# A change to a kernel

A Trainium2 kernel in Tile. Each change is traced through the code before it is run; then its result is given, and at the end why.

## The inputs

From the reference program:

~~~python
D_MODEL = 1024
BATCH = 1
SEQ = 256
DEPTH = 2
N_MEM = 256
RMS_EPS = 1e-6
MAX_POS_OFFSET = 1024
MASK_VALUE = -1e30
SSM_GROUPS = 32
SSM_GROUP_CH = 16
SSM_WIDTH = SSM_GROUPS * SSM_GROUP_CH
SSM_STATE = 64
MLA_HEADS = 8
MLA_Q_RANK = 512
MLA_KV_RANK = 256
MLA_NOPE = 64
MLA_ROPE = 32
MLA_V = 64
MLA_WIDTH = MLA_HEADS * MLA_V
ROPE_THETA = 10000.0
Q_BLOCK = 128
HG_HEADS = 4
HG_DK = 128
HG_DV = 128
HG_WIDTH = HG_HEADS * HG_DK
HG_CHUNK = 64
X_HEADS = 4
X_HEAD_DIM = 128
X_WIDTH = X_HEADS * X_HEAD_DIM
D_FF = -(-(8 * D_MODEL) // (3 * 256)) * 256
N_BRANCH = 3
IN_SPLITS = [SSM_WIDTH, MLA_Q_RANK, MLA_KV_RANK, MLA_ROPE,
             HG_HEADS * HG_DK, HG_HEADS * HG_DK, HG_HEADS * HG_DV, HG_HEADS * HG_DV,
             N_BRANCH * D_MODEL]
D_IN = sum(IN_SPLITS)
HEAD_DIM = 64
SWA_Q_HEADS = 8
SWA_KV_HEADS = 2
WINDOW = 128
BLOCK = 128
DIFF_HEADS = 4
DIFF_QK_DIM = 64
DIFF_V_DIM = 2 * DIFF_QK_DIM
D_FF_2 = ((8 * D_MODEL // 3 + 127) // 128) * 128
EPS = 1e-6
def setup_inputs(seed=0):
    out = dict(first_inputs(seed))
    for name, value in second_inputs(seed + 1).items():
        if name != "x":
            out[name + "_2"] = value
    return out
def setup_inputs(seed=0):
    import zlib
    import numpy as np
    out = dict(_drawn_inputs(seed))
    spreads = {}
    factors = {'ssm_lam_re': 8.0,
     'ssm_lam_im': 2.754,
     'ssm_b_re': 3.882,
     'ssm_b_im': 3.739,
     'ssm_c_re': 3.892,
     'ssm_c_im': 3.839,
     'ssm_log_step': 2.934,
     'mla_q_norm': 6.066,
     'norm_cross': 5.526,
     'norm_mem': 2.714,
     'qn_a_2': 8.0,
     'kn_a_2': 8.0,
     'sink_2': 8.0,
     'qn_b_2': 5.236,
     'kn_b_2': 5.571,
     'lk2_2': 3.676,
     'subln_2': 3.592,
     'g_ffn_2': 3.082,
     'conv_b_2': 4.446}
    for name, (base, spread) in spreads.items():
        noise = np.random.default_rng([zlib.crc32(name.encode()), seed]).standard_normal(out[name].shape)
        drawn = base * np.exp(spread * noise) if base else spread * noise
        out[name] = __import__('jax').numpy.asarray(drawn.astype(out[name].dtype))
    for name, factor in factors.items():
        out[name] = (out[name] * factor).astype(out[name].dtype)
    return out
~~~

## The kernel

This version passes the check below. Parts that the changes do not touch are left out, as marked.

~~~python
import math
import numpy as np
import concourse.bass as bass
import concourse.tile as tile
from concourse import mybir
F32 = mybir.dt.float32
F32R = mybir.dt.float32r
BF16 = mybir.dt.bfloat16
I32 = mybir.dt.int32
AF = mybir.ActivationFunctionType
ALU = mybir.AluOpType
AX = mybir.AxisListType
PSUM = bass.MemoryType.PSUM
MUL, ADD, SUB, MAX, MIN = ALU.mult, ALU.add, ALU.subtract, ALU.max, ALU.min
P = 128
D = 1024
L = 2
# ... lines 18 to 20 left out
PP_S5 = 56
PP_LB = 2 * PP_S5
PP_CV = PP_LB + 8
# ... lines 24 to 30 stand in the diff
    return np.ascontiguousarray(w.transpose(0, 4, 1, 3, 2, 5)).reshape(
        l, n // nc, k // (P * nk), P, nk * nc
    )
def _pairs(w, n):
    l, k, _ = w.shape
    return w.reshape(l, k, 2, n, P).transpose(0, 1, 3, 2, 4).reshape(l, k, 2 * n * P)
def _layout(i):
# ... lines 38 to 81 left out
    o["rows2"] = np.concatenate(
# ... lines 83 to 86 left out
        axis=1,
    )
    pp = np.zeros((P, PP_N), np.float32)
# ... lines 90 to 105 left out
    for k, n in enumerate(("ssm_c_re", "ssm_c_im")):
        bc[:, :, 2 + k] = i[n].transpose(0, 1, 3, 2).reshape(L, 16, P, 16).transpose(0, 2, 1, 3)
    o["bc"] = bc.reshape(L, P, 1024)
    c = np.zeros((P, C_N), np.float32)
    c[:, C_ID : C_ID + P] = np.eye(P)
    c[:, C_T : C_T + P] = np.arange(1, P + 1)
    c[:, C_FREQ : C_FREQ + 16] = np.float32(10000.0) ** (-np.arange(16, dtype=np.float32) / np.float32(16))
# ... lines 113 to 120 stand in the diff
    o["masks"] = np.concatenate(
        [np.eye(P), np.where(b <= a, 0.0, neg), np.where(b >= a, 0.0, neg)], axis=1
    ).astype(np.float32)
    o["lev"] = np.concatenate(
        [((a // h) % 2 == 0) & (b // h == a // h + 1) for h in LEVELS], axis=1
    ).astype(np.float32)
# ... lines 127 to 129 left out
    if TAP is not None and name in TAP:
# ... lines 131 to 138 left out
def two_block_kernel(tc, a, out, stop=None):
    nc = tc.nc
    V, S, T, G = nc.vector, nc.scalar, nc.tensor, nc.gpsimd
    from contextlib import ExitStack
    with ExitStack() as es:
        pool = lambda name, bufs=1, **k: es.enter_context(tc.tile_pool(name=name, bufs=bufs, **k))
# ... lines 145 to 151 stand in the diff
        cnt = [0]
        def nm(s):
            cnt[0] += 1
            return f"{s}_{cnt[0]}"
        def slot(k, shape, dt=F32):
            return slots.tile(shape, dt, name=nm(k), tag=k)
        def small(n, dt=F32):
            return sm.tile([P, n], dt, name=nm("sm"), tag="sm")
        def ax(shape, dt=F32):
            return axp.tile(shape, dt, name=nm("ax"), tag="ax")
        def mm_(shape):
            return mmp.tile(shape, F32, name=nm("mm"), tag="mm")
        def urgent(n=2500):
            return tc.high_priority(offset=n)
        def pe_order():
            return tc.manual_schedule(engines={mybir.EngineType.PE})
        def tt(o, x, y, op):
            V.tensor_tensor(out=o, in0=x, in1=y, op=op)
        def ts(o, x, s1, s2=None, op0=MUL, op1=ADD):
            if s2 is None:
                V.tensor_scalar(out=o, in0=x, scalar1=s1, scalar2=None, op0=op0)
            else:
                V.tensor_scalar(out=o, in0=x, scalar1=s1, scalar2=s2, op0=op0, op1=op1)
        def stt(o, x, s, y, op0, op1):
            V.scalar_tensor_tensor(out=o, in0=x, scalar=s, in1=y, op0=op0, op1=op1)
        def act(o, x, f, **k):
            S.activation(out=o, in_=x, func=f, **k)
        def cp(o, x):
            act(o, x, AF.Copy)
        def bc(ap, n):
# ... lines 182 to 203 stand in the diff
        V.memset(nhalf, -0.5)
        zero = cpool.tile([P, 1], F32, name="zero")
        V.memset(zero, 0.0)
        def tr(o, x_):
            k = x_.shape[0]
            T.transpose(o, x_, ident[0:k, 0:k])
        def grep(r):
            g = np_.tile([P, D], F32, name=nm("g"), tag="g")
            nc.sync.dma_start(out=g, in_=a["gains"][r : r + 1, :].to_broadcast([P, D]))
            return g
        def split(hi, lo, src, scale=None):
# ... lines 215 to 217 left out
            else:
                act(hi, src, AF.Copy, scale=scale)
                stt(lo, src, scale, hi.bitcast(F32), MUL, SUB)
        def wload(src, n):
            with urgent():
                raw = wr.tile([P, n], F32, name=nm("wr"), tag="w")
                nc.sync.dma_start(out=raw, in_=src)
                hi = wh.tile([P, n], F32R, name=nm("wh"), tag="w")
                lo = wl.tile([P, n], F32R, name=nm("wl"), tag="w")
                split(hi, lo, raw)
            return hi, lo
        def mm3(ps, ah, al, bh, bl, start, stop):
            T.matmul(ps, lhsT=ah, rhs=bh, start=start, stop=False)
            T.matmul(ps, lhsT=ah, rhs=bl, start=False, stop=False)
            T.matmul(ps, lhsT=al, rhs=bh, start=False, stop=stop)
        def gemm_a(us, xx, t, ps, first=True, last=True):
            ks = [(u, j) for u in us for j in range(u[3])]
            for q, ((hi, lo, k0, nk, step, col, n), j) in enumerate(ks):
                c0 = j * step + col
                mm3(
                    ps[:, 0:n],
                    xx.hi(k0 + j)[:, t * P : (t + 1) * P], xx.lo(k0 + j)[:, t * P : (t + 1) * P],
                    hi[:, c0 : c0 + n], lo[:, c0 : c0 + n],
                    first and q == 0, last and q == len(ks) - 1,
                )
        def units(src, nk, n):
            return [wload(src[kg], nk * n) + (kg * nk, nk, n, 0, n) for kg in range(src.shape[0])]
        def proj_a(src, nk, n, xx, evac, by_t=False):
            us = units(src, nk, n)
            pss = [mm_([P, 512]) for t in range(2)]
            if by_t:
                for t in range(2):
                    gemm_a(us, xx, t, pss[t])
                    evac(t, pss[t])
                return
            for q, u in enumerate(us):
                for t in range(2):
                    gemm_a([u], xx, t, pss[t], q == 0, q == len(us) - 1)
            with urgent():
                for t in range(2):
                    evac(t, pss[t])
        def proj_b(src, nk, xx, evac):
            us = units(src, nk, 256)
# ... lines 261 to 272 left out
        def rms(src, n, junk, scale=1.0):
            ss = small(1)
            act(junk, src, AF.Square, scale=scale, accum_out=ss)
            return rpow(ss, 1, n)
# ... lines 277 to 281 left out
        def xtile(tagh, tagl, n, w=256):
            hi = slot(tagh, [P, n, w], F32R)
            lo = slot(tagl, [P, n, w], F32R)
            return hi, lo
# ... lines 286 to 291 left out
        def htile():
            hi = hp_.tile([P, 8, 256], F32R, name=nm("hh"), tag="hh")
            lo = hp_.tile([P, 8, 256], F32R, name=nm("hl"), tag="hl")
            return hi, lo
        def trans_split(src, n, hi, lo, k0, t, scale=None):
            for i0 in range(0, n, 4):
                m = min(4, n - i0)
                pt = ax([P, m, P])
                for i in range(m):
                    tr(pt[:, i, :], src[:, (i0 + i) * P : (i0 + i + 1) * P])
                c = slice(k0 + i0, k0 + i0 + m)
                split(hi[:, c, t * P : (t + 1) * P], lo[:, c, t * P : (t + 1) * P], pt, scale)
        def norm_t(src, n, g, hi, lo, t, k0=0):
            xs = sp.tile([P, n], F32, name=nm("xs"), tag="xs")
            rs = rms(src, n, xs)
            stt(xs, src, rs, g, MUL, MUL)
            trans_split(xs, n // P, hi, lo, k0, t)
# ... lines 309 to 317 stand in the diff
        def residual(t, c, ps):
            tt(x[t][:, c * 512 : (c + 1) * 512], x[t][:, c * 512 : (c + 1) * 512], ps, ADD)
        def proj_resid(src, xx, nxt):
# ... lines 321 to 328 left out
        def dexp(y, n, want_m1=False):
            yc, nf, f, p, s = (cpool.tile([P, 16], F32, name=nm("de"), tag=f"de{k}")[:, 0:n] for k in range(5))
# ... lines 331 to 347 left out
            m1 = cpool.tile([P, 16], F32, name=nm("dem"), tag="dem")[:, 0:n]
            tt(m1, p, s_, MUL)
            ts(s, s_, -1.0, None, ADD)
# ... lines 351 to 358 stand in the diff
                stt(ang, nf, -cst, ang, MUL, ADD)
        SIN_S = 6.2831845
        lbe = cpool.tile([P, 8], F32, name="lbe")
        hga, hgc, hgn = (cpool.tile([P, 8], F32, name=f"hg{k}") for k in range(3))
        def hg_bounds():
# ... lines 364 to 369 left out
            sv, rv = small(4), small(4)
# ... lines 371 to 383 left out
        rc = cpool.tile([P, 2, 32], F32, name="rc")
        rs_ = cpool.tile([P, 2, 32], F32, name="rs")
        def rope1_tables():
            pf = small(2)
            V.tensor_copy(pf, pos)
# ... lines 389 to 395 stand in the diff
                act(ab, ang, AF.Abs)
                act(rc[:, t, 0:16], ab, AF.Sin, scale=-1.0, bias=hpi)
                V.tensor_copy(rc[:, t, 16:32], rc[:, t, 0:16])
                ts(rs_[:, t, 0:16], rs_[:, t, 16:32], -1.0)
        hpi = cpool.tile([P, 1], F32, name="hpi")
# ... lines 401 to 406 left out
        def softmax_rows(ps, p, h, scale, smax=None):
# ... lines 408 to 412 left out
            else:
                ts(nb, mx, -scale)
                tt(nb, nb, smax, MIN)
            for k in range(h):
                act(p[:, k, :], ps[:, k, :], AF.Exp, scale=scale, bias=nb[:, k : k + 1], accum_out=sums[:, k : k + 1])
# ... lines 418 to 424 stand in the diff
            y, th = s5t("s5y"), s5t("s5th")
            tt(y, lre, st, MUL)
            tt(th, lim, st, MUL)
            r_, m1 = dexp(y, 16, True)
# ... lines 429 to 435 stand in the diff
            V.tensor_copy(nf, nn)
            tt(phi, phi, nf, SUB)
            ts(phh, phi, 384.0, None, ADD)
            ts(phh, phh, -384.0, None, ADD)
            tt(phl, phi, phh, SUB)
            ts(th, th, 3.1415925, -3.1415925, MIN, MAX)
            sh, sn, cm = s5t("s5sh"), s5t("s5sn"), s5t("s5cm")
# ... lines 443 to 445 left out
            re, im, lr = s5t("s5re"), s5t("s5im"), s5t("s5lr")
# ... lines 447 to 451 left out
            r2 = s5t("s5r2")
# ... lines 453 to 458 left out
            cr, ci = s5t("s5cr"), s5t("s5ci")
            for c, p1, p2, op in ((cr, (re, lre), (im, lim), ADD), (ci, (im, lre), (re, lim), SUB)):
                tt(q1, p1[0], p1[1], MUL)
# ... lines 462 to 473 stand in the diff
                tt(g1, g1, n, SUB)
                tt(g1, g1, g2, ADD)
                ts(g1, g1, 0.5, -0.5, MIN, MAX)
# ... lines 477 to 494 stand in the diff
                    tt(t1, y[0], bc(p1, 16), MUL)
                    tt(t2, y[1], bc(p2, 16), MUL)
                    for g, h in enumerate(halves):
                        if k and sign < 0:
                            stt(o(k, g), t1[h], -1.0, t2[h], MUL, SUB)
                        else:
# ... lines 501 to 508 stand in the diff
            tt(q4, ci, li, MUL)
            tt(q1, q3, q4, SUB)
            tt(q3, cr, li, MUL)
            tt(q4, ci, lr, MUL)
# ... lines 513 to 520 stand in the diff
            tt(q1, q3, q4, SUB)
# ... lines 522 to 542 stand in the diff
                b = 64 * e
                cp(dd[b : b + 64, :, b + 32 : b + 64], pd[b : b + 64])
                cp(dd[b : b + 32, :, b : b + 32], pd[b + 32 : b + 64])
# ... lines 546 to 552 stand in the diff
            for u in range(2):
                def ev(ps):
                    for jm in range(4):
                        for i in range(2):
                            b = 64 * (jm % 2) + 32 * i
                            cp(
                                uv[b : b + 32, 2 * u : 2 * u + 2, jm // 2, :],
                                ps[32 * jm : 32 * jm + 32].rearrange("p q (k i) -> p q k i", i=2)[:, :, :, i],
# ... lines 561 to 583 stand in the diff
                    tt(w[:, :, 1], w[:, :, 1], tm[:, :, 0], SUB)
                    for jj in range(2):
                        rb = r2[:, 2 * p + jj : 2 * p + jj + 1].to_broadcast([P, P])
                        for k in range(2):
                            z = w[:, jj, k, :]
# ... lines 589 to 607 stand in the diff
                act(g, y, AF.Square)
                ts(g, g, 0.044715, 1.0, MUL, ADD)
                tt(g, g, y, MUL)
                act(g, g, AF.Tanh, scale=math.sqrt(2.0 / math.pi))
                stt(y, g, 1.0, y, ADD, MUL)
                yf = sp.tile([P, 2, 256], F32, name=nm("xs"), tag="xs")
# ... lines 614 to 621 left out
                split(yh[:, 2 * hf : 2 * hf + 2, :], yl[:, 2 * hf : 2 * hf + 2, :], yf, 0.5)
            return mkx((yh, yl, 4))
# ... lines 624 to 632 stand in the diff
                norm_t(ps[:, 0:256], 256, rows[:, R1_KV : R1_KV + 256], *kv, t)
                rope_apply(
# ... lines 635 to 642 stand in the diff
            qT = slot("Q", [P, 8, 256])
            kT = slot("K", [P, 8, 256])
            for g in range(2):
# ... lines 646 to 652 stand in the diff
                    for h in range(4):
                        tr(pt[0:96, h, :], q[:, h, :])
                    cp(qT[0:96, 4 * g : 4 * g + 4, t * P : (t + 1) * P], pt[0:96])
                proj_a(a["w_uq"][l, g], 2, 384, qx, ev)
            us = [wload(a["w_ukv"][l, 0, k], 1024) for k in range(2)]
            for i2 in range(2):
                ps = mm_([P, 2, 256])
                with pe_order():
                    for i in range(2):
                        c0 = (2 * i2 + i) * P
# ... lines 663 to 671 left out
            for t in range(2):
# ... lines 673 to 675 left out
                pt = ax([P, P])
# ... lines 677 to 679 left out
        def mla_attn(qkv, oh, ol):
            qT, kT, v = qkv
            scale = 1.0 / math.sqrt(96.0)
            for i in range(4):
# ... lines 684 to 693 left out
                pt = slot("C%d" % (1 + i % 2), [P, 768])
# ... lines 695 to 701 left out
                t0, t1 = ax([P, 2, 256]), ax([P, 2, P])
# ... lines 703 to 712 left out
                for kb in range(2):
                    for e in range(2):
                        h, o = 2 * i + e, ot[64 * e : 64 * e + 64]
                        T.matmul(
                            o if kb == 0 else o[:, P:256], lhsT=v[:, kb, h * 64 : h * 64 + 64],
                            rhs=(q0, q1)[kb][:, e, :], start=(kb == 0), stop=(kb == 1),
# ... lines 719 to 740 stand in the diff
            v, gg = slot("HV", [P, 2, 512]), slot("HG", [P, 2, 512])
            def ev_v(t, ps):
                cp(v[:, t, :], ps)
            def ev_g(t, ps):
                th = sp.tile([P, 512], F32, name=nm("xs"), tag="xs")
                act(th, ps, AF.Tanh, scale=0.5)
                stt(gg[:, t, :], th, 1.0, ps, ADD, MUL)
                gv = gg[:, t, :].rearrange("p (h e) -> p h e", h=4)
                tt(gv, gv, bm(rows[:, R1_G : R1_G + P], 4), MUL)
            proj_a(a["w_hi"][l, 0], 2, 512, xx, ev_v)
            proj_a(a["w_hg"][l, 0], 2, 512, xx, ev_g)
            return v, gg
        def hg_main(front, vg, oh, ol):
            f, kL, qR = front
            v, gg = vg
            st = [slot("ST%d" % b, [P, 4, P]) for b in range(3)]
            def products(b):
                ps = ax([P, 4, P])
                for h in range(4):
                    T.matmul(
                        ps[:, h, :], lhsT=kL[:, h, b * P : (b + 1) * P], rhs=qR[:, h, b * P : (b + 1) * P],
                        start=True, stop=True,
                    )
                return ps
# ... lines 765 to 771 stand in the diff
                kv = kL.rearrange("p a (n w h) -> p (a n) w h", w=2, h=h)
                qv = qR.rearrange("p a (n w h) -> p (a n) w h", w=2, h=h)
                tv = tl.rearrange("p a (n w) -> p (a n) w", w=2)
                nb = 512 // h
                tt(kv[:, :, 0, :], kv[:, :, 0, :], tv[:, :, 1:2].to_broadcast([P, nb, h]), MUL)
                tt(qv[:, :, 1, :], qv[:, :, 1, :], tv[:, :, 0:1].to_broadcast([P, nb, h]), MUL)
                if h < 64:
                    w = 512 // h
                    t2 = tls[:, t0 : t0 + w].rearrange("p (a n) -> p a n", a=4)
                    t0 += w
                    tt(t2.rearrange("p a n -> p (a n)"), tv[:, :, 0], tv[:, :, 1], MUL)
                    tl = t2
# ... lines 784 to 787 left out
            for b in range(2):
# ... lines 789 to 795 left out
                y = sp.tile([P, 4, P], F32, name=nm("xs"), tag="xs")
                ss = small(4)
                for h in range(4):
                    act(y[:, h, :], ps[:, h, :], AF.Square, scale=0.5, accum_out=ss[:, h : h + 1])
                r4 = small(4)
                ts(r4, rpow(ss, 4, P), 0.25)
# ... lines 802 to 827 stand in the diff
                    a["w_gt"][l, 2 * i + c], 2, 512, hx,
                    lambda t, ps: act(g[:, t, :], ps, AF.Tanh, scale=0.5),
                )
                return g
            def branch(i, src, ox, first):
                for c in range(2):
                    g = gates(i, c)
                    def ev(t, ps):
                        m = mm2[t][:, c * 512 : (c + 1) * 512]
                        if first:
                            stt(m, g[:, t, :], 1.0, ps, ADD, MUL)
                        else:
                            stt(g[:, t, :], g[:, t, :], 1.0, ps, ADD, MUL)
                            tt(m, m, g[:, t, :], ADD)
# ... lines 842 to 849 stand in the diff
                for t in range(2):
                    pg, po = mm_([P, 512]), mm_([P, 512])
                    gemm_a(zg, yx, t, pg)
                    gemm_a(zo, yx, t, po)
                    z = sp.tile([P, 512], F32, name=nm("xs"), tag="xs")
                    m = mm2[t][:, c * 512 : (c + 1) * 512]
                    act(z, pg, AF.Tanh, scale=0.5)
                    stt(z, z, 1.0, po, ADD, MUL)
# ... lines 858 to 873 stand in the diff
            cx = nx.X()
            qT, kT, v = slot("UT", [P, 4, 256]), slot("YL", [P, 4, 256]), slot("C2", [P, 2, 512])
            for u in range(2):
                proj_b(a["w_xk"][l, u], 4, mx, lambda ps: cp(kT[:, 2 * u : 2 * u + 2], ps))
# ... lines 878 to 884 stand in the diff
                for t in range(2):
                    s = ax([P, 2, 256])
                    for e in range(2):
                        T.matmul(
# ... lines 889 to 896 left out
                    pt = ax([P, 2, 2, P])
# ... lines 898 to 910 left out
            nf = Norm(6 + l)
            proj_resid(a["w_xo"][l], mkx((oh, ol, 4)), nf)
            return nf
        def ffn(src_gu, src_dn, hx, middle, nxt):
# ... lines 915 to 926 left out
            LAG = 3
# ... lines 928 to 931 left out
                        chunk[j // 4] = xtile(*(("OH", "OL"), ("PH", "PL"), ("HV", "HG"))[k], 4)
# ... lines 933 to 976 left out
        def tables2(l):
            lam0 = 0.8 - 0.6 * math.exp(-0.3 * l)
# ... lines 979 to 987 stand in the diff
            pr = cpool.tile([P, 2, 64], F32, name=nm("lamp"), tag="lamp")
            ls, nlam, nsink = s5t("ls", 2), s5t("nlam", 1), s5t("nsink", 8)
            tt(pr, rows[:, R2_LAM : R2_LAM + 128].rearrange("p (a d) -> p a d", a=2),
               rows[:, R2_LAM + 128 : R2_LAM + 256].rearrange("p (a d) -> p a d", a=2), MUL)
            V.tensor_reduce(out=ls, in_=pr, axis=AX.X, op=ADD)
# ... lines 993 to 997 left out
        def qk_norm_rope(ps, t, h, t1, t2, strided):
# ... lines 999 to 1002 left out
            ss = small(h)
# ... lines 1004 to 1007 left out
            m2 = sp.tile([P, h, 64], F32, name=nm("xs"), tag="xs")
# ... lines 1009 to 1016 left out
        def layer2(l, norm, nxt_ffn, nxt):
# ... lines 1018 to 1024 left out
            def ev(gi, h, dst, strided=False):
                def f(t, ps):
                    m2 = qk_norm_rope(ps[:, 0 : h * 64], t, h, tb[:, gi, 0, t, :], tb[:, gi, 1, t, :], strided)
                    pt = ax([P, h // 2, P])
                    for i in range(h // 2):
                        tr(pt[:, i, :], m2[:, i * P : (i + 1) * P])
                    if len(dst.shape) == 3:
                        cp(dst[:, :, t * P : (t + 1) * P], pt)
                    else:
                        for e in range(2):
                            k = slice(64 * e, 64 * e + 64)
                            cp(dst[k, :, e, t * P : (t + 1) * P], pt[k])
                return f
# ... lines 1038 to 1042 left out
            yah, yal = xtile("OH", "OL", 4)
            ybh, ybl = xtile("PH", "PL", 4)
# ... lines 1045 to 1082 left out
            for h in range(4):
# ... lines 1084 to 1098 left out
                pt = ax([P, 2, 2, P])
# ... lines 1100 to 1114 left out
                ss = small(2)
# ... lines 1116 to 1118 left out
                r2 = small(2)
# ... lines 1120 to 1122 left out
                pt = ax([P, 256])
                for b in range(2):
                    tr(pt[:, b * P : (b + 1) * P], y[:, b, :])
                split(ybh[:, h, :], ybl[:, h, :], pt)
            proj_resid(a["w_out2"][l], mkx((yah, yal, 4), (ybh, ybl, 4)), nxt_ffn)
# ... lines 1128 to 1141 stand in the diff
                return
            if l + 1 < L:
                nx = Norm(l + 1)
                nxt = nx
            else:
                gf = grep(8)
                nx = Norm(9)
                def nxt(t):
                    xs = sp.tile([P, D], F32, name=nm("xs"), tag="xs")
                    rs = rms(x[t], D, xs)
                    stt(x[t], x[t], rs, gf, MUL, MUL)
# ... lines 1153 to 1159 stand in the diff
                return
        for l in range(L):
            nf = Norm(11 + l)
            if l + 1 < L:
                nx2 = Norm(10)
                layer2(l, nx, nf, nx2)
                nx = nx2
# ... lines 1167 to 1184 left out
~~~

## The check

Each version is built for the chip and then run in the instruction-level simulator with its race detector on. The run must end, and the outputs must be finite and agree with the reference within bounds. A version can fail by a data race, a semaphore race, a deadlock, NaN or inf, wrong values, a read of memory that it has not written, or a refusal by the build. The simulator fills memory that was never written with NaN and refuses most reads of bytes that still belong to an earlier tile. Tile gives a tile its slot at its first write; tiles of one tag take their slots in the order in which the code first writes them, while other ready work may be reordered; a deadlock over slots is found when the kernel is built.

## Change 1, to the kernel above

~~~diff
--- before.py
+++ after.py
@@ -24,7 +24,8 @@
 PP_N = PP_CV + 2 * 88
 R1_Q, R1_KV, R1_G, R1_N = 0, 512, 768, 896
 R2_G, R2_SUB, R2_SINK, R2_LAM, R2_N = 0, 256, 384, 392, 648
-C_ID, C_T, C_FREQ, C_CC, C_SS, C_N = 0, 128, 256, 272, 400, 528
+S5_C, S5_D, S5_T, S5_N = 512, 768, 896, 1408
+C_ID, C_T, C_FREQ, C_N = 0, 128, 256, 272
 def _pack(w, nk, nc):
     l, k, n = w.shape
     w = w.reshape(l, k // (P * nk), nk, P, n // nc, nc)
@@ -113,8 +114,9 @@
     inv = np.float32(1.0) / np.float32(10000.0) ** (np.arange(0, 64, 2, dtype=np.float32) / np.float32(64))
     ang = (np.arange(256, dtype=np.float32)[:, None] * inv[None]).astype(np.float64).reshape(2, P, 32)
     cos, sin = np.cos(ang).transpose(1, 0, 2), np.sin(ang).transpose(1, 0, 2)
-    c[:, C_CC : C_CC + 128] = np.concatenate([cos, cos], axis=2).reshape(P, 128)
-    c[:, C_SS : C_SS + 128] = np.concatenate([-sin, sin], axis=2).reshape(P, 128)
+    cc = np.concatenate([cos, cos], axis=2).reshape(P, 128)
+    ss = np.concatenate([-sin, sin], axis=2).reshape(P, 128)
+    o["rope2"] = np.concatenate([cc, ss], axis=1).astype(np.float32)
     o["consts"] = c
     a, b = np.arange(P)[:, None], np.arange(P)[None]
     neg = -1.0e30
@@ -145,7 +147,7 @@
         cpool = pool("const")
         wr, wh, wl = pool("wr", 4), pool("wh", 4), pool("wl", 4)
         xp, hp_, np_, sp = pool("x"), pool("h"), pool("nrep", 1), pool("xs", 2)
-        slots = pool("slots")
+        slots, s5p = pool("slots"), pool("s5p", 2)
         sm = pool("small", 24)
         mmp = pool("mm", 4, space=PSUM)
         axp = pool("ax", 4, space=PSUM)
@@ -182,22 +184,13 @@
             return ap.unsqueeze(2).to_broadcast([ap.shape[0], ap.shape[1], n])
         def bm(ap, n):
             return ap.unsqueeze(1).to_broadcast([ap.shape[0], n, ap.shape[1]])
+        sw = [tc.dram_tile([8, P, S5_N], F32, name=f"sw{l}") for l in range(L)]
         con = cpool.tile([P, C_N], F32, name="con")
-        nc.sync.dma_start(out=con, in_=a["consts"])
         x = [xp.tile([P, D], F32, name=f"x{t}") for t in range(2)]
-        for t in range(2):
-            nc.sync.dma_start(out=x[t], in_=a["x"][t])
+        pp = cpool.tile([P, PP_N], F32, name="pp")
+        pos = cpool.tile([P, 2], I32, name="pos")
         mk = cpool.tile([P, 384], BF16, name="mk")
         lev = cpool.tile([P, 7, P], mybir.dt.uint8, name="lev")
-        m_raw, l_raw = slot("C1", [P, 384]), slot("C2", [P, 7, P])
-        nc.sync.dma_start(out=m_raw, in_=a["masks"])
-        nc.sync.dma_start(out=l_raw, in_=a["lev"].rearrange("p (l n) -> p l n", l=7))
-        G.tensor_copy(mk, m_raw)
-        G.tensor_copy(lev, l_raw)
-        pp = cpool.tile([P, PP_N], F32, name="pp")
-        nc.sync.dma_start(out=pp, in_=a["pp"])
-        pos = cpool.tile([P, 2], I32, name="pos")
-        nc.sync.dma_start(out=pos, in_=a["pos"])
         ident = con[:, C_ID : C_ID + P]
         identb, causal, anti = mk[:, 0:128], mk[:, 128:256], mk[:, 256:384]
         nhalf = cpool.tile([P, 16], F32, name="nhalf")
@@ -309,9 +302,11 @@
         class Norm:
             def __init__(self, row):
                 self.row, self.h = row, None
+            def load(self):
+                self.g, self.h = grep(self.row), htile()
             def __call__(self, t):
                 if self.h is None:
-                    self.g, self.h = grep(self.row), htile()
+                    self.load()
                 norm_t(x[t], D, self.g, *self.h, t)
             def X(self):
                 return mkx(self.h + (8,))
@@ -351,8 +346,7 @@
             tt(m1, m1, s, ADD)
             return e, m1
         TWO_PI = 2.0 * math.pi
-        def reduce_2pi(ang, n, w):
-            nf = small(w) if w <= 16 else None
+        def reduce_2pi(ang, n, nf):
             ts(n, ang, 1.0 / TWO_PI, 0.0, MUL, ADD)
             V.tensor_copy(nf, n)
             for cst in (6.28125, 0.0019340515136718750, 1.2556659146e-06):
@@ -389,7 +383,7 @@
             for t in range(2):
                 ang, nn = small(16), small(16, I32)
                 ts(ang, con[:, C_FREQ : C_FREQ + 16], pf[:, t : t + 1])
-                reduce_2pi(ang, nn, 16)
+                reduce_2pi(ang, nn, small(16))
                 ts(ang, ang, 3.1415925, -3.1415925, MIN, MAX)
                 act(rs_[:, t, 16:32], ang, AF.Sin)
                 ab = small(16)
@@ -418,7 +412,7 @@
             return sums, nb
         def s5t(n, w=16, dt=F32):
             return cpool.tile([P, w], dt, name=nm(n), tag=n)
-        def s5_prep(l):
+        def s5_prep(l, at):
             o = l * PP_S5
             lre, lim, lst = (pp[:, o + 16 * k : o + 16 * k + 16] for k in range(3))
             st = dexp(lst, 16)
@@ -429,7 +423,7 @@
             r = s5t("s5r")
             V.tensor_copy(r, r_)
             nn, nf = s5t("s5n", dt=I32), s5t("s5nf")
-            reduce_2pi(th, nn, 16)
+            reduce_2pi(th, nn, nf)
             phi, phh, phl = s5t("s5p"), s5t("s5ph"), s5t("s5pl")
             ts(phi, th, 2.0 / TWO_PI)
             V.tensor_copy(nn, phi)
@@ -462,12 +456,12 @@
                 tt(q2, p2[0], p2[1], MUL)
                 tt(c, q1, q2, op)
                 tt(c, c, den, MUL)
-            cs, sn = slot("TC", [P, 16, P]), slot("TS", [P, 16, P])
             tv = con[:, C_T : C_T + P]
+            sv = sw[l].rearrange("n p c -> p n c")
+            g1, g2 = (slot(("GT0", "GT1")[k], [P, 8, P]) for k in range(2))
+            n = slot("W1", [P, 8, P], I32)
             for hh in range(2):
                 js = slice(8 * hh, 8 * hh + 8)
-                g1, g2 = sn[:, js, :], cs[:, js, :]
-                n = slot("GT0", [P, 8, P], I32)
                 tt(g1, bm(tv, 8), bc(phh[:, js], P), MUL)
                 tt(g2, bm(tv, 8), bc(phl[:, js], P), MUL)
                 tt(n, g1, g2, ADD)
@@ -477,18 +471,22 @@
                 act(g2, g1, AF.Abs)
                 act(g1, g1, AF.Sin, scale=SIN_S)
                 act(g2, g2, AF.Sin, scale=-SIN_S, bias=hpi)
-            return dict(r2=r2, coef=(cr, ci), lam=(lr, im), cs=cs, sn=sn)
-        def s5_bc(l, prep):
-            raw = slot("YL", [P, 4, 16, 16])
+                for k, g in enumerate((g2, g1)):
+                    c = S5_T + 256 * k
+                    G.dma_start(
+                        out=sv[:, 4 * hh : 4 * hh + 4, c : c + 256],
+                        in_=g.rearrange("p (n e) t -> p n (e t)", e=2),
+                    )
+            raw = at["raw"].tile([P, 4, 16, 16], F32, name=nm("raw"), tag="g" if at["raw"] is np_ else "YL")
             nc.sync.dma_start(out=raw, in_=a["bc"][l].rearrange("p (k j h) -> p k j h", k=4, j=16))
-            bd = [slot("A%d" % (1 + k), [P, 16, 64]) for k in range(2)]
-            cd = [slot("C%d" % (1 + k), [P, 16, 64]) for k in range(2)]
-            bT = [slot("QK"[k], [P, 16, P]) for k in range(2)]
-            c0 = slot("HV", [P, 2, 16, 32])
-            dd = slot("M1", [P, 8, P])
-            for z in bd + cd + bT + [c0, dd]:
+            bd = [slot(at["bd"][k], [P, 16, 64]) for k in range(2)]
+            cd = [slot(k, [P, 16, 64]) for k in ("GT1", "W2")]
+            bT = slot("W1", [P, 2, 2, 2, P])
+            c0 = [slot("ST%d" % (1 + k), [P, 16, 32]) for k in range(2)]
+            dd = slot("GT0", [P, 8, P])
+            for z in bd + cd + c0 + [bT, dd]:
                 G.memset(z, 0.0)
-            t1, t2 = slot("B1", [P, 16, 16]), slot("B2", [P, 16, 16])
+            t1, t2 = (lambda z: (z[:, 0], z[:, 1]))(slot("ST0", [P, 2, 16, 16]))
             halves = [slice(64 * g, 64 * g + 64) for g in range(2)]
             def cmul(o, x1, x2, y, sign=1.0):
                 for k, (p1, p2, op) in enumerate(((x1, x2, SUB), (x2, x1, ADD))):
@@ -501,8 +499,7 @@
                             tt(o(k, g), t1[h], t2[h], op)
             def block(z, at):
                 return lambda k, g: z[k][halves[g], :, at + 16 * g : at + 16 * g + 16]
-            cr, ci = prep["coef"]
-            lr, li = prep["lam"]
+            li = im
             q1, q2, q3, q4 = (s5t("s5l%d" % k) for k in range(4))
             cmul(block(bd, 32), cr, ci, (raw[:, 0], raw[:, 1]))
             tt(q3, cr, lr, MUL)
@@ -513,8 +510,8 @@
             tt(q2, q3, q4, ADD)
             cmul(block(bd, 0), q1, q2, (raw[:, 0], raw[:, 1]))
             for g, h in enumerate(halves):
-                cp(c0[h, 0, :, 16 * g : 16 * g + 16], raw[h, 2])
-                act(c0[h, 1, :, 16 * g : 16 * g + 16], raw[h, 3], AF.Copy, scale=-1.0)
+                cp(c0[0][h, :, 16 * g : 16 * g + 16], raw[h, 2])
+                act(c0[1][h, :, 16 * g : 16 * g + 16], raw[h, 3], AF.Copy, scale=-1.0)
             cmul(block(cd, 0), lr, li, (raw[:, 2], raw[:, 3]), -1.0)
             tt(q3, lr, lr, MUL)
             tt(q4, li, li, MUL)
@@ -522,21 +519,28 @@
             stt(q2, lr, 2.0, li, MUL, MUL)
             cmul(block(cd, 32), q1, q2, (raw[:, 2], raw[:, 3]), -1.0)
             for k in range(2):
-                for p4 in range(2):
-                    pt = ax([P, 4, P])
-                    for p in range(4):
-                        j = 2 * (4 * p4 + p)
-                        tr(pt[:, p, :], bd[k][:, j : j + 2, :].rearrange("p a b -> p (a b)"))
-                    for e in range(2):
-                        h = halves[e]
-                        o = bT[k].rearrange("p (n e) s -> p n e s", e=2)
-                        cp(o[h, 4 * p4 : 4 * p4 + 4, e, :], pt[h])
+                G.dma_start(
+                    out=sv[:, :, S5_C + 128 * k : S5_C + 128 * k + 128],
+                    in_=cd[k].rearrange("p (n e) m -> p n (e m)", e=2),
+                )
+            for p2 in range(4):
+                pt = ax([P, 2, 2, P])
+                for n in range(2):
+                    for k in range(2):
+                        j = 2 * (2 * p2 + n)
+                        tr(pt[:, n, k, :], bd[k][:, j : j + 2, :].rearrange("p a b -> p (a b)"))
+                for e in range(2):
+                    h = halves[e]
+                    cp(bT[h, :, :, e, :], pt[h])
+                G.dma_start(
+                    out=sv[:, 2 * p2 : 2 * p2 + 2, 0:512], in_=bT.rearrange("p n k e s -> p n (k e s)")
+                )
             pd = ax([P, 8, 32])
             with pe_order():
                 for j in range(16):
                     for k in range(2):
                         T.matmul(
-                            pd[64 * (j % 2) : 64 * (j % 2) + 64, j // 2, :], lhsT=bd[k][:, j, :], rhs=c0[:, k, j, :],
+                            pd[64 * (j % 2) : 64 * (j % 2) + 64, j // 2, :], lhsT=bd[k][:, j, :], rhs=c0[k][:, j, :],
                             start=(k == 0), stop=(k == 1),
                         )
             for e in range(2):
@@ -546,7 +550,8 @@
             o = l * PP_S5 + 48
             for p in range(8):
                 stt(dd[:, p, :], ident, pp[:, o + p : o + p + 1], dd[:, p, :], MUL, ADD)
-            return bT, cd, dd
+            G.dma_start(out=sv[:, :, S5_D : S5_D + P], in_=dd)
+            return r2
         def s5_u(l, xx):
             u2 = slot("UT", [P, 8, P])
             uv = u2.rearrange("p (q n) k -> p q n k", n=2)
@@ -561,23 +566,31 @@
                             )
                 proj_b(a["w_u"][l, u], 4, xx, ev)
             return u2
-        def s5_main(l, u2, prep, bcs):
-            r2, cs, sn = prep["r2"], prep["cs"], prep["sn"]
-            bT, cd, dd = bcs
-            yh, yl = slot("HV", [P, 4, 256], F32R), slot("HG", [P, 4, 256], F32R)
-            wt, xt = slot("A1", [P, 2, 512]), slot("A2", [P, 2, 512])
+        def s5_main(l, u2, r2):
+            yh, yl = xtile("PH", "PL", 4)
+            wt, xt = slot("W1", [P, 2, 512]), slot("W2", [P, 2, 512])
             w = wt[:, 0].rearrange("p (j k t) -> p j k t", j=2, k=2)
             tm = wt[:, 1].rearrange("p (j k t) -> p j k t", j=2, k=2)
             for hf in range(2):
-                y, g = slot("B1", [P, 4, P]), slot("B2", [P, 4, P])
+                y, g = slot("B1", [P, 4, P]), sp.tile([P, 4, P], F32, name=nm("xs"), tag="xs")
                 for p4 in range(4):
                     p = 4 * hf + p4
+                    swt = s5p.tile([P, S5_N], F32, name=nm("s5w"), tag="s5w")
+                    nc.sync.dma_start(out=swt, in_=sw[l][p])
+                    bT = swt[:, 0:512].rearrange("p (k e s) -> p k e s", k=2, e=2)
+                    cd = swt[:, S5_C : S5_C + 256].rearrange("p (k e m) -> p k e m", k=2, e=2)
+                    cs, sn = (
+                        swt[:, S5_T + 256 * k : S5_T + 256 * k + 256].rearrange("p (e t) -> p e t", e=2)
+                        for k in range(2)
+                    )
                     bu = ax([P, 2, 2, P])
-                    for jj in range(2):
-                        for k in range(2):
-                            T.matmul(bu[:, jj, k, :], lhsT=bT[k][:, 2 * p + jj, :], rhs=u2[:, p, :], start=True, stop=True)
-                    c3, s3 = cs[:, 2 * p : 2 * p + 2, :], sn[:, 2 * p : 2 * p + 2, :]
-                    c4, s4 = (z.unsqueeze(2).to_broadcast([P, 2, 2, P]) for z in (c3, s3))
+                    with urgent():
+                        for jj in range(2):
+                            for k in range(2):
+                                T.matmul(
+                                    bu[:, jj, k, :], lhsT=bT[:, k, jj, :], rhs=u2[:, p, :], start=True, stop=True
+                                )
+                    c4, s4 = (z.unsqueeze(2).to_broadcast([P, 2, 2, P]) for z in (cs, sn))
                     tt(w, bu, c4, MUL)
                     tt(tm, bu, s4, MUL)
                     tt(w[:, :, 0], w[:, :, 0], tm[:, :, 1], ADD)
@@ -589,19 +602,19 @@
                             V.tensor_tensor_scan(out=z, data0=rb, data1=z, initial=0.0, op0=MUL, op1=ADD)
                     xr = xt[:, p % 2].rearrange("p (k j t) -> p k j t", k=2, j=2)
                     zr, zi = w[:, :, 0], w[:, :, 1]
-                    tt(xr[:, 0], zr, c3, MUL)
-                    tt(tm[:, 0], zi, s3, MUL)
+                    tt(xr[:, 0], zr, cs, MUL)
+                    tt(tm[:, 0], zi, sn, MUL)
                     tt(xr[:, 0], xr[:, 0], tm[:, 0], SUB)
-                    tt(xr[:, 1], zr, s3, MUL)
-                    tt(tm[:, 1], zi, c3, MUL)
+                    tt(xr[:, 1], zr, sn, MUL)
+                    tt(tm[:, 1], zi, cs, MUL)
                     tt(xr[:, 1], xr[:, 1], tm[:, 1], ADD)
                     yp = ax([P, P])
-                    with pe_order():
-                        T.matmul(yp, lhsT=dd[:, p, :], rhs=u2[:, p, :], start=True, stop=False)
+                    with urgent(), pe_order():
+                        T.matmul(yp, lhsT=swt[:, S5_D : S5_D + P], rhs=u2[:, p, :], start=True, stop=False)
                         for k in range(2):
                             for jj in range(2):
                                 T.matmul(
-                                    yp[64 * jj : 64 * jj + 64, 1:P], lhsT=cd[k][:, 2 * p + jj, :],
+                                    yp[64 * jj : 64 * jj + 64, 1:P], lhsT=cd[:, k, jj, :],
                                     rhs=xr[:, k, jj, 0 : P - 1], start=False, stop=(k == 1),
                                 )
                     cp(y[:, p4, :], yp)
@@ -624,9 +637,9 @@
         def mla_front(l, xx, rows):
             ql = xtile("A1", "A2", 4)
             kv = xtile("B1", "B2", 2)
-            kpe = cpool.tile([P, 2, 96], F32, name=nm("kpe"), tag="kpe")
+            kpe = slot("HV", [P, 2, 96])
             V.memset(kpe, 0.0)
-            tmp = cpool.tile([P, 2, 1, 32], F32, name=nm("kpt"), tag="kpt")
+            tmp = sp.tile([P, 2, 1, 32], F32, name=nm("xs"), tag="xs")
             def ev_q(t, ps):
                 norm_t(ps, 512, rows[:, R1_Q : R1_Q + 512], *ql, t)
             def ev_kv(t, ps):
@@ -635,8 +648,13 @@
                     kpe[:, t : t + 1, 64:96], ps[:, 256:288].unsqueeze(1), rc[:, t], rs_[:, t], 1, 16,
                     tmp[:, 0], tmp[:, 1],
                 )
-            proj_a(a["w_ql"][l, 0], 2, 512, xx, ev_q, by_t=True)
-            proj_a(a["w_kv"][l, 0], 2, 288, xx, ev_kv)
+            ukv, uql = units(a["w_kv"][l, 0], 2, 288), units(a["w_ql"][l, 0], 2, 512)
+            for t in range(2):
+                for us, ev in ((ukv, ev_kv), (uql, ev_q)):
+                    ps = mm_([P, 512])
+                    gemm_a(us, xx, t, ps)
+                    with urgent():
+                        ev(t, ps)
             return mkx(ql + (4,)), mkx(kv + (2,)), kpe
         def mla_qkv(l, front):
             qx, kx, kpe = front
@@ -646,7 +664,7 @@
                 def ev(t, ps):
                     pv = ps[:, 0:384].rearrange("p (h d) -> p h d", h=4)
                     q = slot("C%d" % (1 + t), [P, 4, 96])
-                    tmp = slot("MG1", [P, 2, 4, 32])
+                    tmp = sp.tile([P, 2, 4, 32], F32, name=nm("xs"), tag="xs")
                     cp(q[:, :, 0:64], pv[:, :, 0:64])
                     rope_apply(q[:, :, 64:96], pv[:, :, 64:96], rc[:, t], rs_[:, t], 4, 16, tmp[:, 0], tmp[:, 1])
                     pt = ax([P, 4, P])
@@ -719,22 +737,22 @@
                         )
                 split(oh[:, i, :], ol[:, i, :], ot)
         def hg_front(l, xx):
-            fk, qt = slot("Q", [P, 2, 4, 256]), slot("K", [P, 2, 4, 256])
-            f, kL, qR, th = fk[:, 0], fk[:, 1], qt[:, 0], qt[:, 1]
+            f, kL, qR = (slot(k, [P, 4, 256]) for k in ("MG1", "B2", "YL"))
             for u in range(2):
                 def ev_f(ps):
-                    hs = slice(2 * u, 2 * u + 2)
-                    act(th[:, hs], ps, AF.Tanh, scale=0.5)
-                    for h in range(2 * u, 2 * u + 2):
+                    th = sp.tile([P, 2, 256], F32, name=nm("xs"), tag="xs")
+                    act(th, ps, AF.Tanh, scale=0.5)
+                    for i in range(2):
+                        h = 2 * u + i
                         c = slice(4 * l + h, 4 * l + h + 1)
-                        act(f[:, h], th[:, h], AF.Identity, scale=hgc[:, c], bias=hga[:, c])
-                        ts(kL[:, h], th[:, h], hgn[:, c], hgc[:, c], MUL, ADD)
+                        act(f[:, h], th[:, i], AF.Identity, scale=hgc[:, c], bias=hga[:, c])
+                        ts(kL[:, h], th[:, i], hgn[:, c], hgc[:, c], MUL, ADD)
                 proj_b(a["w_hf"][l, u], 4, xx, ev_f)
             for u in range(2):
                 def ev_q(ps):
-                    hs = slice(2 * u, 2 * u + 2)
-                    act(th[:, hs], ps, AF.Tanh, scale=0.5)
-                    stt(qR[:, hs], th[:, hs], 1.0, ps, ADD, MUL)
+                    th = sp.tile([P, 2, 256], F32, name=nm("xs"), tag="xs")
+                    act(th, ps, AF.Tanh, scale=0.5)
+                    stt(qR[:, 2 * u : 2 * u + 2], th, 1.0, ps, ADD, MUL)
                 proj_b(a["w_hq"][l, u], 4, xx, ev_q)
             return f, kL, qR
         def hg_vg(l, xx, rows):
@@ -765,7 +783,7 @@
             for b in range(2):
                 tt(st[b], products(b), bm(ident, 4), MUL)
             tt(qR, qR, f, MUL)
-            tl, tls, t0 = f, slot("YL", [P, 1024]), 0
+            tl, tls, t0 = f, np_.tile([P, D], F32, name=nm("g"), tag="g"), 0
             for n, h in enumerate(LEVELS):
                 for b in range(2):
                     V.copy_predicated(st[b], bm(lev[:, n, :], 4), products(b))
@@ -802,26 +820,25 @@
                 tt(y, ps, bc(r4, P), MUL)
                 tt(y, y, gg[:, b, :].rearrange("p (h e) -> p h e", h=4), MUL)
                 trans_split(y.rearrange("p h e -> p (h e)"), 4, oh, ol, 0, b)
-        def layer1(l, norm):
+        def layer1(l, norm, prep):
             hx = norm.X()
             rows = slot("MG0", [P, R1_N])
             nc.sync.dma_start(out=rows, in_=a["rows1"][l : l + 1, :].to_broadcast([P, R1_N]))
             front = mla_front(l, hx, rows)
-            vg = hg_vg(l, hx, rows)
+            u2 = s5_u(l, hx)
             qkv = mla_qkv(l, front)
-            u2 = s5_u(l, hx)
-            if l == 0:
-                s5_preps[0] = s5_prep(0)
+            if prep:
+                s5_r2[l] = s5_prep(l, dict(bd=("PH", "PL"), raw=np_))
             oh, ol = xtile("OH", "OL", 4)
             mla_attn(qkv, oh, ol)
             ox1 = mkx((oh, ol, 4))
             hf = hg_front(l, hx)
-            oh2, ol2 = xtile("PH", "PL", 4)
+            vg = hg_vg(l, hx, rows)
+            oh2, ol2 = xtile("A1", "A2", 4)
             hg_main(hf, vg, oh2, ol2)
             ox2 = mkx((oh2, ol2, 4))
-            bcs = s5_bc(l, s5_preps[l])
-            yx = s5_main(l, u2, s5_preps[l], bcs)
-            mm2 = [slot("MG%d" % t, [P, D]) for t in range(2)]
+            yx = s5_main(l, u2, s5_r2[l])
+            mm2 = (lambda z: (z[:, 0], z[:, 1]))(slot("Q", [P, 2, D]))
             def gates(i, c):
                 g = slot("GT%d" % c, [P, 2, 512])
                 proj_a(
@@ -842,8 +859,17 @@
                     proj_a(src[c], 2, 512, ox, ev)
             branch(1, a["w_mo"][l], ox1, True)
             branch(2, a["w_ho"][l], ox2, False)
-            mth, mtl = slot("Q", [P, 2, 4, 256], F32R), slot("K", [P, 2, 4, 256], F32R)
-            mT = [(mth[:, c], mtl[:, c]) for c in range(2)]
+            gm = grep(4 + l)
+            memT = [xtile("OH", "OL", 4), xtile("A1", "A2", 4)]
+            for t in range(2):
+                m_ = slot("C%d" % (1 + t), [P, D])
+                nc.sync.dma_start(out=m_, in_=a["mem"][t])
+                xs = sp.tile([P, D], F32, name=nm("xs"), tag="xs")
+                rs = rms(m_, D, xs)
+                stt(xs, m_, rs, gm, MUL, MUL)
+                for c in range(2):
+                    trans_split(xs[:, c * 512 : (c + 1) * 512], 4, *memT[c], 0, t)
+            mT = [(lambda z: (z[:, 0], z[:, 1]))(slot("K", [P, 2, 4, 256], F32R)), xtile("HV", "HG", 4)]
             for c in range(2):
                 g = gates(0, c)
                 zo, zg = units(a["w_glu"][l, c], 2, 512), units(a["w_glu"][l, 2 + c], 2, 512)
@@ -858,16 +884,6 @@
                     stt(z, g[:, t, :], 1.0, z, ADD, MUL)
                     stt(m, z, 0.5, m, MUL, ADD)
                     trans_split(m, 4, *mT[c], 0, t, 0.5)
-            gm = grep(4 + l)
-            memT = [xtile("OH", "OL", 4), xtile("PH", "PL", 4)]
-            for t in range(2):
-                m_ = slot("A%d" % (1 + t), [P, D])
-                nc.sync.dma_start(out=m_, in_=a["mem"][t])
-                xs = sp.tile([P, D], F32, name=nm("xs"), tag="xs")
-                rs = rms(m_, D, xs)
-                stt(xs, m_, rs, gm, MUL, MUL)
-                for c in range(2):
-                    trans_split(xs[:, c * 512 : (c + 1) * 512], 4, *memT[c], 0, t)
             nx = Norm(2 + l)
             proj_resid(a["w_out"][l], mkx(mT[0] + (4,), mT[1] + (4,)), nx)
             mx = mkx(memT[0] + (4,), memT[1] + (4,))
@@ -878,7 +894,7 @@
             for u in range(2):
                 proj_b(a["w_xq"][l, u], 4, cx, lambda ps: cp(qT[:, 2 * u : 2 * u + 2], ps))
             proj_a(a["w_xv"][l, 0], 2, 512, mx, lambda t, ps: cp(v[:, t, :], ps))
-            oh, ol = xtile("A1", "A2", 4)
+            oh, ol = xtile("PH", "PL", 4)
             scale = 1.0 / math.sqrt(128.0)
             for i in range(2):
                 pT = slot(("C1", "M1")[i], [P, 2, 2, 256])
@@ -979,9 +995,11 @@
             rows = slot("HV", [P, R2_N])
             nc.sync.dma_start(out=rows, in_=a["rows2"][l : l + 1, :].to_broadcast([P, R2_N]))
             tb = slot("MG0", [P, 4, 2, 2, 64])
+            cs2 = slot("MG1", [P, 2, 2, 64])
+            nc.sync.dma_start(out=cs2, in_=a["rope2"].rearrange("p (k t d) -> p k t d", k=2, t=2))
             gv = rows[:, 0:256].rearrange("p (g d) -> p g d", g=4)
             for t in range(2):
-                cc, ss = con[:, C_CC + 64 * t : C_CC + 64 * t + 64], con[:, C_SS + 64 * t : C_SS + 64 * t + 64]
+                cc, ss = cs2[:, 0, t], cs2[:, 1, t]
                 tt(tb[:, :, 0, t, :], gv, bm(cc, 4), MUL)
                 tt(tb[:, :, 1, t, 0:32], gv[:, :, 32:64], bm(ss[:, 0:32], 4), MUL)
                 tt(tb[:, :, 1, t, 32:64], gv[:, :, 0:32], bm(ss[:, 32:64], 4), MUL)
@@ -1128,14 +1146,26 @@
             for t in range(2):
                 tap(nc, f"x_att{l}_{t}", x[t])
             ffn(a["w_gu2"][l], a["w_dn2"][l, 0], nxt_ffn.X(), convglu(l), nxt)
+        s5_r2 = {}
+        nx = Norm(0)
+        with urgent(10**6):
+            nc.sync.dma_start(out=x[0], in_=a["x"][0])
+            nx.load()
+            nc.sync.dma_start(out=con, in_=a["consts"])
+            nc.sync.dma_start(out=x[1], in_=a["x"][1])
+            for t in range(2):
+                nx(t)
+        nc.sync.dma_start(out=pp, in_=a["pp"])
+        nc.sync.dma_start(out=pos, in_=a["pos"])
+        rope1_tables()
+        m_raw, l_raw = slot("C1", [P, 384]), slot("C2", [P, 7, P])
+        nc.sync.dma_start(out=m_raw, in_=a["masks"])
+        nc.sync.dma_start(out=l_raw, in_=a["lev"].rearrange("p (l n) -> p l n", l=7))
+        G.tensor_copy(mk, m_raw)
+        G.tensor_copy(lev, l_raw)
         hg_bounds()
-        rope1_tables()
-        s5_preps = {}
-        nx = Norm(0)
-        for t in range(2):
-            nx(t)
         for l in range(L):
-            nf = layer1(l, nx)
+            nf = layer1(l, nx, l == 0)
             for t in range(2):
                 tap(nc, f"x_mix{l}_{t}", x[t])
             if stop == f"mix{l}":
@@ -1153,7 +1183,8 @@
                     nx(t)
             ffn(a["w_gu"][l], a["w_dn"][l, 0], nf.X(), swiglu, nxt)
             if l + 1 < L:
-                s5_preps[1] = s5_prep(1)
+                at = dict(bd=("A1", "A2"), raw=slots)
+                s5_r2[1] = s5_prep(1, at)
             for t in range(2):
                 tap(nc, f"x_ffn{l}_{t}", x[t])
             if stop == f"ffn{l}":
~~~

### Trace

1. The hunks, in order.
 - Constants: `C_CC`/`C_SS` go, `S5_C, S5_D, S5_T, S5_N` arrive, and `o["rope2"]` is a new input [P, 256].
 - Pools: `s5p` with 2 buffers. DRAM tiles `sw[l]` are [8, P, 1408]. The loads of con, x, pp, pos and masks move to the end of the setup.
 - `Norm.load`; `reduce_2pi` takes `nf`.
 - `s5_prep`: absorbs `s5_bc` and writes its tables to `sw[l]`, with slots GT0, GT1, W1, W2, ST0 to ST2, either PH/PL or A1/A2, and `raw` in tag "g" or in YL.
 - `s5_main`: streams `swt` per p, uses PH/PL, W1, W2, B1, and an `xs` tile for `g`.
 - `mla_front`: `kpe` in HV, `tmp` in `xs`, and one t loop over two weight sets. `mla_qkv`: `tmp` in `xs`.
 - `hg_front`: MG1, B2, YL. `hg_main`: `tls` in tag "g".
 - `layer1`: order of calls; `mm2` in Q; memory norm earlier; mT in K and HV/HG; cross output in PH/PL.
 - `tables2`: `cs2` in MG1. Driver: priority load of x, consts and the first norm; `s5_prep(1, at)` after the ffn.

2. Column ranges of `sw`. B takes 0:512, C takes 512 + 128k up to 768, D takes 768:896, T takes 896 + 256k up to 1408, which equals `S5_N`. For p2 = 0 the store writes n = 0:2, for p2 = 3 it writes n = 6:8, each from `bT` [P, 2, 512]. For hh = 1 the trigonometric store writes n = 4:8 from [P, 4, 256]. The readers split k, e, s and k, e, m in the same order. `enumerate((g2, g1))` puts the cosine at k = 0, and `cs` is read at k = 0. Layout agrees.

3. Does the re-used `bT` keep its zeros? `cp(bT[h, :, :, e, :], pt[h])` writes partitions 64e to 64e+63 of entry e only. The other halves stay as `G.memset(z, 0.0)` left them on all four trips. The next trip's write follows the previous DMA's read through Tile's tracking of tile accesses. The zero blocks survive.

4. Are moved loads early enough? `con` is loaded in the code before `nx(t)`, whose `tr` reads `ident`. `pos` comes before `rope1_tables()`, and masks before `layer1`. `pp` comes before `hg_bounds()` and `s5_prep`. Lines 401 to 406 are left out, so nothing is said of them.

5. Tag "g" has one buffer. In layer 0 the order is Norm(0).g, `raw`, `tls`, `gm`, the gains of Norm(2), Norm(6) and Norm(1). Each predecessor's last reader needs none of its successors. No cycle shows here.

6. PH/PL in layer 0 serve `bd`, then yh/yl, then the cross output, then chunks of the ffn. In `layer1` A1/A2 serve ql, then `pT` of `mla_attn`, then oh2/ol2, then memT[1]. Q serves qT, then `mm2` [P, 2, 1024] of 8192 bytes, the same as [P, 8, 256]. All uses are sequential. The slot of mla's v is in left-out lines and is not judged.

7. Tag `xs` has 2 buffers, while `tmp` in `mla_front` stays live from `ev_kv` at t = 0 to t = 1. The norm tiles between rotate through the other free slot: xs for kv t0, then `tmp`, xs for ql t0, xs for kv t1, xs for ql t1. Each norm tile ends inside its own `norm_t`. This alone does not block.

8. The weight tiles in `mla_front`. `ukv, uql = units(a["w_kv"][l, 0], 2, 288), units(a["w_ql"][l, 0], 2, 512)`. How many tiles is that? `_pack` returns the group count `k // (P * nk)`. The input `xx` has 8 blocks of K (`self.h + (8,)`), k = 1024, nk = 2, so 1024 / 256 = 4 groups each. `units` calls `wload` once per group. Each `wload` makes one hi in `wh` and one lo in `wl`, all of tag "w", and the pools are `pool("wh", 4), pool("wl", 4)`. So 8 hi tiles are asked of 4 slots, and 8 lo tiles of 4.

9. When do the first four get released? The new loop is `for t in range(2): for us, ev in ((ukv, ev_kv), (uql, ev_q))`. Trips by hand:
 - (t0, kv): reads ukv[0..3], writes ps number 1 of tag "mm".
 - (t0, ql): reads uql[0..3], writes ps number 2.
 - (t1, kv): reads ukv[0..3] again, writes ps number 3.
 - (t1, ql): reads uql[0..3], writes ps number 4.
 A hi tile of ukv is therefore held until (t1, kv) has read it.

10. Could the scheduler run (t1, kv) before (t0, ql), freeing the slots? PSUM has room: `mmp` holds 4. PE is not under `pe_order` here, and both the weights and xx for t1 are available. The bar is the order of tag "mm": its tiles are first written in the order of the code, so ps 3 cannot receive its first matmul before ps 2 has received its own. The first matmul into ps 2 is `mm3(... hi of uql[0] ...)`. It needs uql[0].hi, which is the fifth tile of tag "w" in `wh`. That tile needs a slot held by one of ukv[0..3], and each of those waits for (t1, kv), the writer of ps 3. The ring is: ps 3 behind ps 2, ps 2 on uql[0], uql[0] on a slot of ukv, and ukv on ps 3's matmuls.

11. Does anything open this ring? `urgent()` in `wload` and around `ev` changes only priorities, never the number of slots. Could raw tiles help? `wr` tiles are free once split, but the hi and lo outputs of the split are what is missing. Might 288-wide tiles share a slot with others? Slots of one tag are whole tiles of the largest size, so no. The old code's `proj_a(w_ql, ..., by_t=True)` held 4 tiles over both t and finished them before w_kv loaded; the glu loop's `zo, zg` are of K = 512, 2 + 2 = 4 tiles. Both stop exactly at 4, whereas this place needs at least 5 for the first matmul of ql.

12. Remaining places in short. The two-use pattern in `s5_main` (bu, yp per p on 4 `ax` slots, `swt` on 2) closes: each `swt` ends with yp's matmuls of its own p. Space: TC and TS (16 KiB) leave and W1, W2, s5p and a larger B2 come; the total cannot be formed from the printed lines. The Trainium skill's PSUM page says that a start matmul clears its bank and quadrants; yp keeps its full-width start first under `pe_order`, so that order stands.

13. Weighing: the slot ring of steps 8 to 10 lies in the first projection of layer 0, depends on no timing, and holds for every order that the "mm" tag permits. Slot deadlocks are found when the kernel is built, ahead of any simulated access. The forecast is a deadlock over the `wh`/`wl` slots in `mla_front`.

Verdict before the run: it deadlocks (chance of passing: 4 in 100).

### Result

The version deadlocked.

~~~text
DeadlockException: Deadlock detected!
Tile wh_60_287 (needed by I-289, InstActivation from kernel.py::180) is waiting for a slot of tag 'w' of pool 'wh' (bufs=4); all of that tag's slots are held by wh_48_263, wh_51_269, wh_54_275, wh_57_281.
Tile wr_96_474 (needed by I-475, InstDMACopy from kernel.py::217) is waiting for a slot of tag 'w' of pool 'wr' (bufs=4); all of that tag's slots are held by wr_59_285, wr_62_291, wr_65_297, wr_68_303.
Tile MG0_1084_6172 (needed by I-6173, InstDMACopy from kernel.py::826) is waiting for a slot of tag 'MG0' of pool 'slots' (bufs=1); all of that tag's slots are held by MG0_40_252.
Tile s5r2_1056_5976 (needed by I-5977, InstTensorTensor from kernel.py::171) is waiting for a slot of tag 's5r2' of pool 'const' (bufs=1); all of that tag's slots are held by s5r2_184_907.
If the tiles on a line above must be live at the same time, raise bufs= for their tag or give some of them another tag.
  line 1212, in kernel: with tile.TileContext(nc) as tc:
~~~

## Trying a fix

Steps 8 to 10 found this: wh_48_263 to wh_57_281 fill the 4 slots as the hi tiles of ukv, wh_60_287 is uql[0]'s. The repair must finish both t of one weight set before loading the next, which needs no larger pool.

~~~diff
--- before.py
+++ after.py
@@ -649,7 +649,7 @@
                     tmp[:, 0], tmp[:, 1],
                 )
-            ukv, uql = units(a["w_kv"][l, 0], 2, 288), units(a["w_ql"][l, 0], 2, 512)
-            for t in range(2):
-                for us, ev in ((ukv, ev_kv), (uql, ev_q)):
+            for src, n, ev in ((a["w_kv"], 288, ev_kv), (a["w_ql"], 512, ev_q)):
+                us = units(src[l, 0], 2, n)
+                for t in range(2):
                     ps = mm_([P, 512])
                     gemm_a(us, xx, t, ps)
~~~

Each pass now holds 4 hi and 4 lo tiles, and both of its t trips read them before uql asks for a slot. The tile tmp ends with the kv pass, so tag xs keeps a free slot for each norm. What remains is whatever the deadlock hid: the new slot assignments against left-out lines and the reads of the sw tiles from DRAM. The SBUF total is untouched by the patch. These weigh moderately. Chance of passing: 77 in 100.

The patched version passed the check.

The run confirms that no slot ring is left and that the outputs agree, though the patched version was not run on a chip. The patch cures the fault for the check. The try said that the repair must finish both `t` of one set before loading the next; that is stricter than needed. The raw tiles of the next set may load earlier, and each hi or lo slot passes on once both `t` have read its own tile. Raising `bufs` of `wh` and `wl`, as the message suggests, is another way if the space allows it. It gives up the interleave of the two weight sets within each `t`, and keeps `w_kv` first and the `urgent()` evacuation. The new slot assignments and the `sw` reads passed together with it.

## Why change 1 failed

The rule that decides the case is Tile's: tiles of one tag are first written in code order, and a slot is free only after its tile's last access, here that of its last reader. For `ukv` that reader wrote the third `mm` tile, behind the second, which needed `uql[0]`. Before the change, each `proj_a` call read one set of 4 tiles, and no read of that set by either `t` waited for a tile of the next set.

On a chip. The build stops while the instructions are being ordered, so no program exists and nothing reaches a chip.

The trace in hindsight. Steps 8 to 10 decided it, and the runs bear them out. Recounted, step 11's limit also holds: the `zo` and `zg` sets are 2 + 2 = 4 tiles. Its remark that the old code finished `w_ql` before `w_kv` loaded is true only of the code order, since the raw loads could run ahead. Step 12 says that a start matmul clears its bank and quadrants; it clears their written-bits, not the data. The ordering of the `mm` tag in step 10 is right by Tile's rule but is not named in the message. Steps 4, 6 and 12 left points open on left-out lines or a space total that cannot be formed. The patched version keeps that code and passed.

To carry over. When a change loads two weight sets before a loop that reads both on every trip, count the tiles of their shared tag against its `bufs`, and check whether the reader that would free a slot must write a tile that comes, within its own tag, after one whose first write still waits for that slot.
